# A change to a kernel

A Trainium2 kernel in raw Bass. Each change is traced through the code before it is run; then its result is given, and at the end why.

## The inputs

From the reference program:

~~~python
D_MODEL = 1024
BATCH = 1
SEQ = 256
DEPTH = 1
MOBA_HEAD_DIM = 64
MOBA_HEADS = (D_MODEL // 2) // MOBA_HEAD_DIM
MOBA_WIDTH = MOBA_HEADS * MOBA_HEAD_DIM
MOBA_BLOCK = 256
MOBA_TOPK = 3
Q_BLOCK = 128
GLA_HEADS = 4
GLA_VAL_DIM = (D_MODEL // 2) // GLA_HEADS
GLA_KEY_DIM = GLA_VAL_DIM // 2
GLA_VWIDTH = GLA_HEADS * GLA_VAL_DIM
GLA_KWIDTH = GLA_HEADS * GLA_KEY_DIM
GLA_GATE_RANK = 16
GLA_GATE_TAU = 16.0
GLA_CHUNK = 64
MIX_WIDTH = MOBA_WIDTH + GLA_VWIDTH
IN_COLS = 3 * MOBA_WIDTH + 2 * GLA_KWIDTH + 2 * GLA_VWIDTH + GLA_GATE_RANK
D_FF = 256 * ((8 * D_MODEL // 3 + 255) // 256)
CONV_WIDTH = 3
ROPE_THETA = 10000.0
EPS = 1e-6
CHUNK = 64
D_FF_2 = 2816
FFN_RES_WEIGHT = 0.5
ADA_SUBLAYERS = 3
ADA_WIDTH = ADA_SUBLAYERS * 3 * D_MODEL
MLA_HEADS = 8
MLA_Q_RANK = 256
MLA_KV_RANK = 128
MLA_NOPE = 64
MLA_ROPE = 32
MLA_V = 64
CA_HEADS = 8
CA_HEAD_DIM = 64
CA_LEFT_CHUNKS = 8
CA_BAND = CA_LEFT_CHUNKS + 1
MAX_REL_DIST = 256
CA_WIDTH = CA_HEADS * CA_HEAD_DIM
def setup_inputs(seed=0):
    out = dict(first_inputs(seed))
    for name, value in second_inputs(seed + 1).items():
        if name != "x":
            out[name + "_2"] = value
    return out
def setup_inputs(seed=0):
    import zlib
    import numpy as np
    out = dict(_drawn_inputs(seed))
    spreads = {}
    factors = {'attn_norm_g': 2.708,
     'b_gate': 3.076,
     'gla_norm_g': 6.217,
     'ffn_norm_g': 3.948,
     'conv_b': 3.994,
     'final_norm_g': 2.769,
     'mla_q_norm_2': 8.0,
     'mla_kv_norm_2': 3.218,
     'rel_bias_2': 4.312,
     'ffn2_norm_2': 3.782}
    for name, (base, spread) in spreads.items():
        noise = np.random.default_rng([zlib.crc32(name.encode()), seed]).standard_normal(out[name].shape)
        drawn = base * np.exp(spread * noise) if base else spread * noise
        out[name] = __import__('jax').numpy.asarray(drawn.astype(out[name].dtype))
    for name, factor in factors.items():
        out[name] = (out[name] * factor).astype(out[name].dtype)
    return out
~~~

## The kernel

This version passes the check below. Parts that the changes do not touch are left out, as marked.

~~~python
from contextlib import ExitStack
import numpy as np
import concourse.bass as bass
from concourse import mybir
P = 128
D = 1024
S = 256
KC = D // P
DFF = 2816
FT = DFF // P
HALF = 1024
NSLOT = 4
# ... lines 13 to 17 left out
LEVELS = 7
# ... lines 19 to 30 left out
C_BR = C_IN2 + 18
# ... lines 32 to 52 left out
def build(nc, w, ada_w, x_in, cols_in, tab_in, gmask_in, glr_in, gup_in, bias_in, c_in, pos_in, out):
# ... lines 54 to 60 left out
    with ExitStack() as ctx:
        sb = lambda name, shape, dt=F32: ctx.enter_context(nc.sbuf_tensor(name, shape, dt))
        sem = lambda name: ctx.enter_context(nc.semaphore(name))
# ... lines 64 to 67 left out
        xn = sb("xn", [P, KC, S])
# ... lines 69 to 76 left out
        ident = sb("ident", [P, P])
# ... lines 78 to 81 left out
        def phase(names, early=()):
            made = {}
            def place(tensors):
                guards = [nc.sbuf_tensor(n, s, d) for n, s, d in tensors]
                for (n, _, _), g in zip(tensors, guards):
                    made[n] = g.__enter__()
                return reversed(guards)
            kept = place(names[:-1])
            for g in place(early):
                g.__exit__(None, None, None)
            for g in place(names[-1:]):
                g.__exit__(None, None, None)
            for g in kept:
                g.__exit__(None, None, None)
            return made
        ffn = phase([("act_hi", [P, FT, S], F32R), ("act_lo", [P, FT, S], F32R), ("cv", [P, 2, 2, S], F32),
                     ("sg", [P, 2, S], F32), ("av", [P, 2, S], F32), ("ada_raw", [P, 4, HALF], F32),
# ... lines 99 to 117 stand in the diff
                   early=[("lat", [P, 3, S], F32), ("latsq", [P, 3, S], F32), ("cqh", [P, 3, S], F32R), ("cql", [P, 3, S], F32R)])
        ps = ctx.enter_context(nc.psum_tensor("ps", [P, 8, 512], F32))
# ... lines 120 to 125 left out
        bank_free = [sem("bank0_free"), sem("bank1_free")]
        pick_ready, mean_ready, consts_ready, pool_zero = sem("pick_ready"), sem("mean_ready"), sem("consts_ready"), sem("pool_zero")
# ... lines 128 to 136 left out
        glr_done, glr_sb, gup_done, z_done, ls_done = map(sem, ("glr_done", "glr_sb", "gup_done", "z_done", "ls_done"))
        rot_done, rope_done = map(sem, ("rot_done", "rope_done"))
        lv_d, lv_e, lv_q, lv_k, lv_full, lv_copied = map(sem, ("lv_d", "lv_e", "lv_q", "lv_k", "lv_full", "lv_copied"))
        go_full, go_sq, go_ss, go_sd, go_rstd, go_spread, gr_silu, go_v, yg_hi, yg_ready = map(
            sem, ("go_full", "go_sq", "go_ss", "go_sd", "go_rstd", "go_spread", "gr_silu", "go_v", "yg_hi", "yg_ready"))
        at_s, at_m, at_e, at_n, at_t, at_p0, at_p1, at_o, at_yh, at_y = map(
            sem, ("at_s", "at_m", "at_e", "at_n", "at_t", "at_p0", "at_p1", "at_o", "at_yh", "at_y"))
        lat_sq, lat_ss, lat_sd, lat_v, lat_hi, lat_ready2, uq_full = map(
            sem, ("lat_sq", "lat_ss", "lat_sd", "lat_v", "lat_hi", "lat_ready2", "uq_full"))
        pe_rot, pe_done, br_used, br_done, mh_ready, ml_ready, bm_ready = map(
            sem, ("pe_rot", "pe_done", "br_used", "br_done", "mh_ready", "ml_ready", "bm_ready"))
# ... lines 148 to 161 left out
        def later(a, l):
            if l >= LEVELS:
                return a
            if len(a.shape) == 2:
                return a.rearrange("p (m two q) -> p m two q", two=2, q=1 << l)[:, :, 1, :]
            return a.rearrange("p h (m two q) -> p h m two q", two=2, q=1 << l)[:, :, :, 1, :]
        def down_out(ft):
            return ps[:, 4 + ft // 2, (ft % 2) * S:(ft % 2) * S + S] if ft < KC - 1 else ps[:, 3, 0:S]
        class Own:
            def __init__(self, eng, s):
                self.eng, self.s, self.n = eng, s, 0
            def mark(self, ins):
                ins.then_inc(self.s, 1)
                self.n += 1
# ... lines 176 to 202 left out
        def _(pool):
            own = Own(pool, own_pool)
            for j, n in enumerate((D, 256, 128)):
# ... lines 206 to 209 left out
            own.mark(pool.memset(ident[:, :], 0.0))
            own.wait()
# ... lines 212 to 219 stand in the diff
            own.wait()
            for h in range(4):
                pool.memset(b1["g_pick"][32 * h:32 * h + 1, h, :], 1.0).then_inc(pick_ready, 1)
            pool.wait_ge(pick_ready, 4)
            for l in range(LEVELS + 1):
                pool.wait_ge(lv_e, l + 1)
                if l == 0:
# ... lines 227 to 235 stand in the diff
            mod_cols = mod[:, :, :].rearrange("p a b -> p (a b)")
            def move_sum(n, k):
                pool.wait_ge(ada_used, n + 1)
                pool.tensor_copy(mod_cols[:, ds(n, 1)], ada_col[:, k:k + 1]).then_inc(ada_moved, 1)
            def mult_ada(i, k, load=True):
# ... lines 241 to 244 left out
                pool.tensor_tensor(ada_mul[:, k % 2, :], ada_raw[:, k, :], cact[:, :], ALU.mult).then_inc(ada_mult, 1)
# ... lines 246 to 261 left out
            for k in range(2):
                move_sum(NADA - 2 + k, k)
# ... lines 264 to 272 stand in the diff
            ins.then_inc(bm_ready, 1)
        @block.tensor
        def _(pe):
            def three(o, lh, ll, rh, rl, start, stop):
                pe.matmul(o, lh, rh, start=start, stop=False, skip_group_check=True)
                pe.matmul(o, lh, rl, start=False, stop=False, skip_group_check=True)
                return pe.matmul(o, ll, rh, start=False, stop=stop, skip_group_check=True)
            def keep_clock(bank, n):
# ... lines 281 to 288 left out
            def first_two(c, x_wait, between=None):
                u, h = bank_use(c), 2 * c
                if c:
                    for j in range(2):
                        pe.wait_ge(bank_free[(u + j) % 2], (u + j) // 2)
                keep_clock(u % 2, IDLE)
                pe.wait_ge(lo_ready, h + 2)
                for kc in range(4):
                    if kc in [k0 for k0, _ in NEXT]:
                        pe.wait_ge(xl_ready, x_wait + 1 + [k0 for k0, _ in NEXT].index(kc))
# ... lines 299 to 311 left out
            def chunk(c, i=0, tokens_out=False, halves=(0, 1)):
# ... lines 313 to 315 left out
                if halves[0] == 0 and not (isinstance(i, int) and u + 2 * i < 2):
                    pe.wait_ge(bank_free[b], u // 2 + i)
                for half in halves:
                    h = 2 * c + half
                    pe.wait_ge(lo_ready, h + 1 + 4 * i)
                    for k in range(4):
# ... lines 322 to 326 left out
                        for f in range(2):
# ... lines 328 to 331 left out
                            pe.matmul(o, al[:, kc, a], w_hi[:, slot(h), wcol], start=False, stop=False, skip_group_check=True)
                            m = pe.matmul(o, ah[:, kc, a], w_lo[:, slot(h), wcol], start=False, stop=last, skip_group_check=True)
                    m.then_inc(half_used, 1)
            def norm_part(n, j, bank=2, gain=False):
                if not gain:
                    pe.wait_ge(sq_done, len(DONE) * (n - (n > 2)) + j + 1)
                for k in range(DONE[j][0], sum(DONE[j])):
                    m = pe.matmul(ps[:, bank, 0:S], gmean[:, k, :] if gain else mean[:, 0, :], xn[:, k, :],
# ... lines 340 to 365 stand in the diff
                pe.wait_ge(at_p0, g + 1)
                pe.wait_ge(at_p1, g + 1)
# ... lines 368 to 376 stand in the diff
                evacuated(pe, c)
                pe.matmul(ps[:, 2 + c, :], table("perm64", P), b1["qraw"][:, c % 2, :], start=True, stop=True).then_inc(rot_done, 1)
            def level(l):
# ... lines 380 to 398 stand in the diff
                    for v in range(2):
                        chunk(c0 + 2 + v, i=i)
            def down_half(h, rh, rl, i=0, start=False, ends_att=False):
                pe.wait_ge(lo_ready, h + 1 + 4 * i)
                for ft in range(KC):
                    wc = slice(ft * P, ft * P + P)
                    if ends_att and ft == 4:
                        pe.wait_ge(at_y, 4)
# ... lines 407 to 474 left out
            chunk(7, tokens_out=True, halves=(0,))
# ... lines 476 to 488 stand in the diff
                else:
                    pe.wait_ge(lv_copied, 17)
                    evacuated(pe, 9)
                    for h in range(4):
                        o = (h % 2) * S
                        pe.matmul(ps[:, 2 + h // 2, o:o + S], b1["gv"][:, 0, h * P:h * P + P], b1["AT0"][:, h, :],
                                  start=h % 2 == 0, stop=False, skip_group_check=True)
                        m = pe.matmul(ps[:, 2 + h // 2, o + P:o + S], b1["gv"][:, 1, h * P:h * P + P], b1["AT1"][:, h, :],
                                      start=False, stop=True, skip_group_check=True)
                        if h % 2:
                            m.then_inc(go_full, 1)
                chunk(c, tokens_out=c < 10, halves=(1,))
                if g == 0:
                    evacuated(pe, 7)
                if g == 3:
                    for h in range(4):
                        pe.wait_ge(go_sq, h // 2 + 1)
                        m = pe.matmul(ps[32 * h:32 * h + 32, 2, 0:S], mean[:, 2, 0:32], b1["g_sd"][:, h, :], start=True, stop=True,
                                      skip_group_check=True)
# ... lines 508 to 511 left out
            pe.wait_ge(at_y, 3)
# ... lines 513 to 540 left out
            pe.matmul(ps[:, 3, 0:S], table("perm32", P), b2["kpr"][:, :], start=True, stop=True).then_inc(pe_rot, 1)
# ... lines 542 to 546 left out
            for j in range(5):
                u = bank_use(C_UQ) + j
                pe.wait_ge(bank_free[u % 2], u // 2)
# ... lines 550 to 562 left out
            for j in range(2):
                pe.wait_ge(bank_free[(u + j) % 2], (u + j) // 2)
                a = slice(j * P, j * P + P)
                o = ps[:, (u + j) % 2, :]
                s_ = slot(h + 2)
                pe.matmul(o, b2["cqh"][:, 2, a], w_hi[:, s_, 0:512], start=True, stop=False)
                pe.matmul(o, b2["cql"][:, 2, a], w_hi[:, s_, 0:512], start=False, stop=False)
# ... lines 570 to 578 stand in the diff
                att_o(g, b2["pt2"], b2["v2"] if g < 8 else b2["cav"])
            chunk(C_CAV, tokens_out=True, halves=(0,))
            evacuated(pe, bank_use(C_UQ) + 2)
            pe.wait_ge(pe_done, 1)
            pe.matmul(ps[:, 3, :], table("perm32", P), b2["qpr"][:, :], start=True, stop=True).then_inc(pe_rot, 1)
            chunk(C_CAV, tokens_out=True, halves=(1,))
            chunk(C_CAV + 1, tokens_out=True, halves=(0,))
            pe.wait_ge(pe_done, 2)
# ... lines 587 to 601 left out
            for n in range(4):
                br, c = n // 2, C_BR + n
                if n % 2 == 0:
                    pe.wait_ge(at_y, 8 + 4 * br)
# ... lines 606 to 629 left out
        def _(act):
# ... lines 631 to 656 left out
            def norm_hi(m):
                for j, k in enumerate(NEXT):
                    act.wait_ge(xt_ready, len(NEXT) * m + j + 1)
                    f(tiles(xh, k), tiles(xn, k), ACT.Copy).then_inc(xh_ready, 1)
            def norm_mod_hi(m, sub):
                act.wait_ge(mod_ready, 1 if sub == 0 else 2)
                for j, k in enumerate(NEXT):
# ... lines 664 to 669 left out
                    f(tiles(xh, k), tiles(xn, k), ACT.Copy).then_inc(xh_ready, 1)
            def full(c):
                act.wait_ge(half_used, 2 * c + 2 + (c in FIRST))
                return bank_use(c) % 2
            def bank2(b):
                return ps[:, b, :].rearrange("p (a n) -> p a n", a=2)
# ... lines 676 to 679 left out
            def att_exp(g, sm, st):
                act.wait_ge(at_m, g + 1)
                r = sm[:, g % 2, :]
                for j in range(4):
                    a = slice(j * P, j * P + P) if j < 2 else slice(256 + (j - 2) * S, 256 + (j - 2) * S + S)
                    ins = f(r[:, a], r[:, a], ACT.Exp, bias=st[:, g % 2, 0, j:j + 1], accum_out=st[:, g % 2, 1, j:j + 1])
# ... lines 686 to 698 stand in the diff
                own.wait()
                f(b1["E"][:, l % 2, :, :], b1["E"][:, l % 2, :, :], ACT.Exp, scale=-1.0 / 16).then_inc(lv_e, 1)
# ... lines 701 to 721 left out
            def ada_sum(base, n, i=0):
# ... lines 723 to 726 left out
                f(ada_mul[:, n % 2, :], ada_mul[:, n % 2, :], ACT.Copy, accum_out=ada_col[:, n % 2:n % 2 + 1]).then_inc(ada_used, 1)
# ... lines 728 to 768 left out
            act.wait_ge(pool_zero, 1)
            act.wait_ge(glr_done, 1)
            f(b1["glr"][0:16, :], ps[0:16, 3, 0:S], ACT.Copy).then_inc(glr_sb, 1)
# ... lines 772 to 779 stand in the diff
            for ht in range(2):
# ... lines 781 to 791 stand in the diff
                    act.wait_ge(rope_done, c - 3)
                f(b1["qraw"][:, c % 2, :], ps[:, b, :], ACT.Copy).then_inc(bank_free[b], 1)
            def vals(dst, c, cc):
                b = full(c)
                f(dst[:, :, cc * 256:cc * 256 + 256], bank2(b), ACT.Copy).then_inc(bank_free[b], 1)
            def gr_evac(c, cc):
                b = full(c)
                f(b1["gr"][:, 2 * cc:2 * cc + 2, :], bank2(b), ACT.Copy).then_inc(bank_free[b], 1)
# ... lines 800 to 852 left out
            f(sd[:, 1, :], sd[:, 1, :], ACT.Sqrt, bias=epsc[:, 1:2]).then_inc(sd_done, 1)
# ... lines 854 to 865 left out
            f(b2["latsq"][:, 0:2, :], bank2(b), ACT.Square).then_inc(bank_free[b], 1)
# ... lines 867 to 869 left out
            f(b2["kpr"][:, :], ps[:, b, S:2 * S], ACT.Copy).then_inc(bank_free[b], 1)
            hi(C_IN2 + 3)
            b = full(C_IN2 + 2)
            f(b2["caq"][:, 0:2, :], bank2(b), ACT.Copy).then_inc(bank_free[b], 1)
            hi(C_IN2 + 4)
            act.wait_ge(lat_ss, 1)
            f(b2["l_sd"][:, :, :], bank2(2), ACT.Sqrt, bias=epsc[:, 0:1]).then_inc(lat_sd, 1)
            b = full(C_IN2 + 3)
            f(b2["caq"][:, 2:4, :], bank2(b), ACT.Copy).then_inc(bank_free[b], 1)
# ... lines 879 to 890 stand in the diff
                b = (u0 + j) % 2
                if j < 4:
                    act.wait_ge(uq_full, j + 1)
                else:
                    full(C_UQ)
                if j == 0:
                    f(b2["qn"][:, 0:2, :], bank2(b), ACT.Copy).then_inc(bank_free[b], 1)
                    hi(C_UV, halves=(1,))
# ... lines 899 to 905 stand in the diff
                b = (u0 + j) % 2
                if j == 0:
                    act.wait_ge(uq_full, 5)
                else:
                    full(C_UV)
                f(b2["v2"][:, j, :], ps[:, b, :], ACT.Copy).then_inc(bank_free[b], 1)
# ... lines 912 to 916 left out
            for c in range(8):
# ... lines 918 to 925 left out
                f(b2["th"][:, 2 * c:2 * c + 2, :], bank2(b), ACT.Tanh, scale=0.5).then_inc(bank_free[b], 1)
            for c in range(4):
                hi(C_BR + c + 1)
            for p in range(4):
                act.wait_ge(br_done, p + 1)
                f(pair(xh, p), pair(xn, p), ACT.Copy).then_inc(mh_ready, 1)
# ... lines 932 to 944 left out
        def _(dve):
# ... lines 946 to 956 left out
            def norm_plain(n, m, gain, nxt):
# ... lines 958 to 960 left out
                for j, (k0, n_) in enumerate(NEXT):
                    for k in range(k0, k0 + n_):
                        ins = v.scalar_tensor_tensor(out=xn[:, k, :], in0=X[:, k, :], scalar=col(gain, k), in1=rstd[:, :], op0=ALU.mult, op1=ALU.mult)
# ... lines 964 to 975 left out
            def norm_in_place(n, gain):
                rstd_of(n)
                for p in range(4):
                    for k in (2 * p, 2 * p + 1):
                        ins = v.scalar_tensor_tensor(out=X[:, k, :], in0=X[:, k, :], scalar=col(gain, k), in1=rstd[:, :], op0=ALU.mult, op1=ALU.mult)
# ... lines 981 to 1004 left out
            def full(c):
                dve.wait_ge(half_used, 2 * c + 2)
                return bank_use(c) % 2
# ... lines 1008 to 1012 left out
            def add_down(n, c_end, gate):
                for j, (k0, n_) in enumerate(DONE):
# ... lines 1015 to 1018 left out
                    for k in range(k0, k0 + n_):
                        src = down_out(k)
                        if gate is not None:
                            ins = v.scalar_tensor_tensor(out=X[:, k, :], in0=src, scalar=mod[:, gate, 16 + k:17 + k], in1=X[:, k, :],
                                                         op0=ALU.mult, op1=ALU.add)
                        elif n_ == 1:
                            ins = v.tensor_tensor(X[:, k, :], src, X[:, k, :], ALU.add)
                    if gate is None and n_ == 2:
                        ins = v.tensor_tensor(tiles(X, (k0, 2)), ps[:, 4 + k0 // 2, :].rearrange("p (a n) -> p a n", a=2), tiles(X, (k0, 2)), ALU.add)
# ... lines 1028 to 1056 left out
            def rope(c):
                evacuated(dve, c)
                rt = b1["rt"]
                if c == 2:
                    dve.wait_ge(tab_landed, 16)
                else:
                    dve.wait_ge(rope_done, c - 2)
                two = lambda ap: ap.rearrange("p (a n) -> p a n", a=2)
                v.tensor_tensor(two(rt[:, 0, :]), two(b1["qraw"][:, c % 2, :]), over(table("cos", S), 2), ALU.mult)
# ... lines 1066 to 1079 stand in the diff
                s = st[:, g % 2, 0, :]
# ... lines 1081 to 1089 stand in the diff
                v.tensor_reduce(s[:, 2:4], s1, AX.X, ALU.max, negate=True).then_inc(at_m, 1)
            def att_norm(g, sm, st):
                r = sm[:, g % 2, :]
                dve.wait_ge(at_e, g + 1)
                own.mark(v.reciprocal(st[:, g % 2, 2, :], st[:, g % 2, 1, :]))
                own.wait()
                for j in range(4):
                    a = slice(j * P, j * P + P) if j < 2 else slice(256 + (j - 2) * S, 256 + (j - 2) * S + S)
                    ins = v.tensor_scalar(r[:, a], r[:, a], st[:, g % 2, 2, j:j + 1], None, ALU.mult)
# ... lines 1099 to 1108 stand in the diff
                if l >= 2:
                    dve.wait_ge(lv_k, l - 1)
# ... lines 1111 to 1113 left out
                E = b1["E"][:, l % 2, :, :].rearrange("p a (m q) -> p (a m) q", q=2 * p)
                ref = G[:, :, p - 1:p].to_broadcast([P, 2 * S // (2 * p), 2 * p])
                v.tensor_tensor(E, G, ref, ALU.subtract).then_inc(lv_d, 1)
            def level_q(l):
                dve.wait_ge(lv_e, l + 1)
                if l >= 2:
                    dve.wait_ge(lv_full, 2 * (l - 1))
                v.tensor_tensor(later(b1["QL"][:, l % 2, :, :], l), later(b1["gq"][:, :, :], l), later(b1["E"][:, l % 2, :, :], l),
# ... lines 1122 to 1128 stand in the diff
                    dve.wait_ge(lv_full, n + 1)
                    if n >= 2:
                        dve.wait_ge(lv_copied, n - 1)
# ... lines 1132 to 1138 stand in the diff
                        if l < LEVELS:
                            dst, mask = later(dst, l), later(mask, l)
                            src = src.rearrange("p h (m q) -> p h m q", q=1 << l)
                        v.copy_predicated(dst, mask, src).then_inc(lv_copied, 1)
            def up_step(conv, fi, c, j, i=0):
# ... lines 1144 to 1147 left out
                if conv:
                    dve.wait_ge(cv_base, n)
                    src = lambda t2, k: ps[:, b, t2 * S:t2 * S + S - k]
                    tap = lambda t2, k: cols[:, ds(i * 2 + (COL["conv_w"] + 44 * (2 - k) + j + FT * t2), 1)]
                    y = lambda t2, k: cv[:, vv, t2, k:S]
                    for t2 in range(2):
                        v.scalar_tensor_tensor(out=y(t2, 1), in0=src(t2, 1), scalar=tap(t2, 1), in1=y(t2, 1), op0=ALU.mult, op1=ALU.add).then_inc(cv_own, 1)
                    for t2 in range(2):
                        dve.wait_ge(cv_own, 3 * (j + 1) + 6 * i - 2 + t2)
                        ins = v.scalar_tensor_tensor(out=y(t2, 2), in0=src(t2, 2), scalar=tap(t2, 2), in1=y(t2, 2), op0=ALU.mult, op1=ALU.add)
                        ins.then_inc(cv_gate if t2 == 0 else bank_free[b], 1)
                    lo(c + 2, i=i, halves=(0,))
                    dve.wait_ge(bank_free[b], u // 2 + 1 + i)
                    dve.wait_ge(sg_done, n)
                    v.tensor_tensor(av[:, vv, :], sg[:, vv, :], cv[:, vv, 1, :], ALU.mult).then_inc(cv_own, 1)
# ... lines 1163 to 1198 left out
            def ada_mod(s0, n, gate_scale):
                m = mod[:, s0:s0 + n, :].rearrange("p a b -> p (a b)")
                dve.wait_ge(ada_moved, 24 if s0 == 0 else NADA)
                own.mark(v.tensor_tensor(m, m, cols[:, COL["b_ada"] + 24 * s0:COL["b_ada"] + 24 * (s0 + n)], ALU.add))
                own.wait()
                for s in range(s0, s0 + n):
                    g = COL[("f1_g", "mix_g", "f2_g")[s]]
                    own.mark(v.scalar_tensor_tensor(out=modA[:, s, :], in0=mod[:, s, 8:16], scalar=1.0, in1=cols[:, g:g + KC], op0=ALU.add, op1=ALU.mult))
                    if s == 0:
                        own.wait()
                        g = COL["fin1_g"]
                        v.tensor_tensor(modA[:, s, :], modA[:, s, :], cols[:, g:g + KC], ALU.mult)
                    ins = v.tensor_scalar(mod[:, s, 16:24], mod[:, s, 16:24], gate_scale, None, ALU.mult)
                ins.then_inc(mod_ready, 1)
            norm_plain(0, 0, "attn_g", 1)
# ... lines 1214 to 1220 stand in the diff
            for ht in range(2):
                ins = v.tensor_tensor_scan(b1["G"][:, ht, :], b1["E"][:, 1, 0, :], b1["E"][:, 0, ht, :], 0.0, ALU.mult, ALU.add)
            own.mark(ins)
# ... lines 1224 to 1278 left out
            for j in range(2):
                a = b1["og"][:, 2 * j:2 * j + 2, :]
                dve.wait_ge(go_spread, j + 1)
                for h in (2 * j, 2 * j + 1):
                    ins = v.scalar_tensor_tensor(out=b1["og"][:, h, :], in0=b1["og"][:, h, :], scalar=col("gla_g", h),
# ... lines 1284 to 1287 left out
                v.tensor_tensor(a, a, b1["gr"][:, 2 * j:2 * j + 2, :], ALU.mult).then_inc(go_v, 1)
# ... lines 1289 to 1303 left out
            own.mark(v.reciprocal(lsd[:, :, :], lsd[:, :, :]))
            own.wait()
            for j in range(3):
                ins = v.scalar_tensor_tensor(out=lat[:, j, :], in0=lat[:, j, :], scalar=col("q_g", j) if j < 2 else col("kv_g"),
                                             in1=lsd[:, j // 2, :], op0=ALU.mult, op1=ALU.mult)
            ins.then_inc(lat_v, 1)
            lo(C_IN2 + 5)
# ... lines 1311 to 1335 stand in the diff
            dve.wait_ge(pe_rot, 2)
            dve.wait_ge(pe_done, 1)
            two = lambda ap: ap.rearrange("p (a n) -> p a n", a=2)
            own.mark(v.tensor_tensor(two(b2["rt2"][:, :]), two(ps[:, 3, :]), over(sin2[:, :], 2), ALU.mult))
            own.mark(v.tensor_tensor(two(b2["qpr"][:, :]), two(b2["qpr"][:, :]), over(cos2[:, :], 2), ALU.mult))
            own.wait()
            v.tensor_tensor(b2["qpe"][:, :, :], two(b2["qpr"][:, :]), two(b2["rt2"][:, :]), ALU.add).then_inc(pe_done, 1)
# ... lines 1343 to 1363 left out
            def merge_lo(p):
                dve.wait_ge(mh_ready, p + 1)
                v.tensor_tensor(pair(xl, p), pair(xn, p), pair(xh, p).bitcast(F32), ALU.subtract).then_inc(ml_ready, 1)
            for n in range(4):
                c, br, cc = C_BR + n, n // 2, n % 2
                lo(c + 1)
                dve.wait_ge(half_used, 2 * c + 2)
# ... lines 1371 to 1377 stand in the diff
                        v.tensor_tensor(xn[:, k:k + 2, :], xn[:, k:k + 2, :], dst, ALU.add).then_inc(br_done, 1)
                if n == 2:
# ... lines 1380 to 1486 left out
~~~

## The check

Each version is built for the chip and then run in the instruction-level simulator with its race detector on. The run must end, and the outputs must be finite and agree with the reference within bounds. A version can fail by a data race, a semaphore race, a deadlock, NaN or inf, wrong values, a read of memory that it has not written, or a refusal by the build. The simulator fills memory that was never written with NaN and refuses most reads of bytes that still belong to an earlier tile.

## Change 1, to the kernel above

~~~diff
--- before.py
+++ after.py
@@ -99,19 +99,19 @@
                      ("ada_mul", [P, 2, HALF], F32), ("cact", [P, HALF], F32), ("gmean", [P, KC, P], F32), ("gsq", [P, KC], F32),
                      ("ada_col", [P, 2], F32), ("posi", [P, S], I32)])
         act_hi, act_lo, cv, sg, av, ada_raw, ada_mul, cact, gmean, gsq, ada_col, posi = ffn.values()
-        b1 = phase([("qT", [P, 4, S], F32), ("kz", [P, 2, 4, S], F32), ("mv", [P, 2, 512], F32),
-                    ("gv", [P, 2, 512], F32), ("gq", [P, 2, S], F32), ("gkz", [P, 2, 2, S], F32),
+        b1 = phase([("qT", [P, 4, S], F32), ("kT", [P, 4, S], F32), ("mv", [P, 2, 512], F32),
+                    ("gv", [P, 2, 512], F32), ("gq", [P, 2, S], F32), ("gk", [P, 2, S], F32),
                     ("gr", [P, 4, S], F32), ("G", [P, 2, S], F32), ("E", [P, 2, 2, S], F32),
-                    ("QL", [P, 2, 2, S], F32), ("KL", [P, 2, 2, 2, S], F32), ("AT0", [P, 4, S], F32),
+                    ("QL", [P, 2, 2, S], F32), ("KL", [P, 2, 2, S], F32), ("AT0", [P, 4, S], F32),
                     ("AT1", [P, 4, P], F32), ("og", [P, 4, S], F32), ("qraw", [P, 2, 2 * S], F32),
                     ("rt", [P, 2, 2 * S], F32), ("glr", [P, S], F32), ("w_glr", [P, 128], F32),
                     ("w_gup", [P, S], F32), ("gmask", [P, 8, P], I32), ("g_sd", [P, 4, S], F32),
                     ("yh1", [P, 8, S], F32R), ("yl1", [P, 8, S], F32R), ("sm1", [P, 2, 768], F32),
                     ("pt1", [P, 2, 768], F32), ("st1", [P, 2, 3, 4], F32),
                     ("g_rstd", [P, S], F32), ("g_pick", [P, 4, P], F32)])
-        b2 = phase([("qn", [P, 4, S], F32), ("qpe", [P, 2, S], F32), ("nz", [P, 2, 4, S], F32),
-                    ("kpz", [P, 4, S], F32), ("v2", [P, 2, 512], F32), ("caq", [P, 4, S], F32),
-                    ("caz", [P, 2, 4, S], F32), ("cav", [P, 2, 512], F32), ("l_sd", [P, 2, S], F32), ("kpr", [P, S], F32), ("qpr", [P, 2 * S], F32),
+        b2 = phase([("qn", [P, 4, S], F32), ("qpe", [P, 2, S], F32), ("nk", [P, 4, S], F32),
+                    ("kpe", [P, S], F32), ("v2", [P, 2, 512], F32), ("caq", [P, 4, S], F32),
+                    ("cak", [P, 4, S], F32), ("cav", [P, 2, 512], F32), ("l_sd", [P, 2, S], F32), ("kpr", [P, S], F32), ("qpr", [P, 2 * S], F32),
                     ("rt2", [P, 2 * S], F32), ("yh2", [P, 8, S], F32R), ("yl2", [P, 8, S], F32R),
                     ("sm2", [P, 2, 768], F32), ("pt2", [P, 2, 768], F32), ("st2", [P, 2, 3, 4], F32),
                     ("bm", [P, 8, S], F32), ("th", [P, 16, S], F32)],
@@ -212,8 +212,6 @@
             pool.affine_select(out=ident[:, :], in_=ident[:, :], compare_op=ALU.not_equal, fill=1.0, base=0,
                                pattern=[[-1, P]], channel_multiplier=1).then_inc(consts_ready, 1)
             pool.memset(b1["glr"][:, :], 0.0).then_inc(pool_zero, 1)
-            pool.memset(b1["gkz"][:, :, :, :], 0.0).then_inc(pool_zero, 1)
-            pool.memset(b1["kz"][:, :, :, :], 0.0).then_inc(pool_zero, 1)
             pool.memset(b1["AT0"][:, :, :], 0.0).then_inc(pool_zero, 1)
             pool.memset(b1["AT1"][:, :, :], 0.0).then_inc(pool_zero, 1)
             own.mark(pool.memset(b1["g_pick"][:, :, :], 0.0))
@@ -227,9 +225,7 @@
                     evacuated(pool, 1)
                 if l >= 2:
                     pool.wait_ge(lv_full, 2 * (l - 1))
-                for par in range(2):
-                    ins = pool.tensor_tensor(b1["KL"][:, l % 2, par, :, :], b1["gkz"][:, par, :, :], b1["E"][:, l % 2, :, :], ALU.mult)
-                ins.then_inc(lv_k, 1)
+                pool.tensor_tensor(b1["KL"][:, l % 2, :, :], b1["gk"][:, :, :], b1["E"][:, l % 2, :, :], ALU.mult).then_inc(lv_k, 1)
             def load_ada(n, k):
                 src = ada_w[n, :, :] if isinstance(n, int) else ada_w[ds(n, 1), :, :].rearrange("a p n -> (a p) n")
                 pool.dma_start(ada_raw[:, k, :], src).then_inc(ada_landed[k], 16)
@@ -264,9 +260,6 @@
             pool.wait_ge(mod_ready, 2)
             pool.wait_ge(half_used, 2 * C_IN2)
             pool.dma_start(b2["bm"][:, :, :], bias_in).then_inc(bias_landed, 16)
-            pool.memset(b2["nz"][:, :, :, :], 0.0).then_inc(pool_zero, 1)
-            pool.memset(b2["kpz"][:, :, :], 0.0).then_inc(pool_zero, 1)
-            pool.memset(b2["caz"][:, :, :, :], 0.0).then_inc(pool_zero, 1)
             pool.wait_ge(bias_landed, 16)
             for h in range(8):
                 ins = pool.tensor_tensor(b2["bm"][:, h, :], b2["bm"][:, h, :], table("chunked", S), ALU.add)
@@ -340,26 +333,33 @@
                                   start=k == 0, stop=k == KC - 1, skip_group_check=True)
                 if j == len(DONE) - 1:
                     m.then_inc(ss_done, 1)
-            def att_s(g, q, kz, pe_q=None, pe_k=None):
+            def att_s(g, q, kt, pe_q=None, pe_k=None):
                 a = 4 + 2 * (g % 2)
                 if g >= 2:
                     pe.wait_ge(at_y, g - 1)
                 t4 = g % 4
-                for hh in range(2):
-                    h = 2 * t4 + hh
-                    for (o, qs, n) in ((ps[:, a, hh * P:hh * P + P], 0, P), (ps[:, a + 1, hh * S:hh * S + S], P, S)):
-                        m = pe.matmul(o, q[:, t4, qs:qs + P], kz[:, hh, t4, 0:n], start=True, stop=pe_q is None)
-                        if pe_q is not None:
-                            m = pe.matmul(o, pe_q[:, h // 4, qs:qs + P], pe_k[:, h % 4, 0:n], start=False, stop=True)
+                blocks = ((0, 0, P), (P, P, S))
+                for o, qs, n in blocks:
+                    for hh in range(2):
+                        row = slice(64 * hh, 64 * hh + 64)
+                        m = pe.matmul(ps[:, a + hh, o:o + n], q[row, t4, qs:qs + P], kt[row, t4, 0:n], start=o == 0, stop=pe_q is None and o > 0,
+                                      skip_group_check=True)
+                if pe_q is not None:
+                    for o, qs, n in blocks:
+                        for hh in range(2):
+                            h = 2 * t4 + hh
+                            row = slice(32 * (h % 4), 32 * (h % 4) + 32)
+                            m = pe.matmul(ps[:, a + hh, o:o + n], pe_q[row, h // 4, qs:qs + P], pe_k[row, 0:n], start=False, stop=o > 0,
+                                          skip_group_check=True)
                 m.then_inc(at_s, 1)
             def att_t(g, sm):
                 a = 4 + 2 * (g % 2)
                 r = sm[:, g % 2, :]
                 pe.wait_ge(at_n, g + 1)
                 for hh in range(2):
-                    pe.transpose(ps[:, a + 1, hh * S:hh * S + P], r[:, hh * P:hh * P + P], ident[:, :])
-                    pe.transpose(ps[:, a + 1, hh * S + P:hh * S + S], r[:, 256 + hh * S:256 + hh * S + P], ident[:, :])
-                    m = pe.transpose(ps[:, a, hh * P:hh * P + P], r[:, 256 + hh * S + P:256 + hh * S + S], ident[:, :])
+                    pe.transpose(ps[:, a + hh, 0:P], r[:, hh * P:hh * P + P], ident[:, :])
+                    pe.transpose(ps[:, a + hh, P:S], r[:, 256 + hh * S:256 + hh * S + P], ident[:, :])
+                    m = pe.transpose(ps[:, a + hh, S:S + P], r[:, 256 + hh * S + P:256 + hh * S + S], ident[:, :])
                 m.then_inc(at_t, 1)
             def att_o(g, pt, v):
                 a = 4 + 2 * (g % 2)
@@ -368,9 +368,9 @@
                 for hh in range(2):
                     h = 2 * (g % 4) + hh
                     o = slice(64 * hh, 64 * hh + 64)
-                    pe.matmul(ps[o, a, 256:512], v[:, 0, h * 64:h * 64 + 64], pt[:, g % 2, hh * S:hh * S + S],
+                    pe.matmul(ps[o, a, 0:S], v[:, 0, h * 64:h * 64 + 64], pt[:, g % 2, hh * S:hh * S + S],
                               start=True, stop=False, skip_group_check=True)
-                    m = pe.matmul(ps[o, a, 384:512], v[:, 1, h * 64:h * 64 + 64], pt[:, g % 2, 512 + hh * P:512 + hh * P + P],
+                    m = pe.matmul(ps[o, a, P:S], v[:, 1, h * 64:h * 64 + 64], pt[:, g % 2, 512 + hh * P:512 + hh * P + P],
                                   start=False, stop=True, skip_group_check=True)
                 m.then_inc(at_o, 1)
             def rot(c):
@@ -380,19 +380,29 @@
                 if l <= LEVELS:
                     pe.wait_ge(lv_q, l + 1)
                     pe.wait_ge(lv_k, l + 1)
-                K = (lambda par, ht, a: b1["KL"][:, l % 2, par, ht, a]) if l <= LEVELS else (lambda par, ht, a: b1["gkz"][:, par, ht, a])
-                Q = (lambda ht, a: later(b1["QL"][:, l % 2, ht, a], l)) if l <= LEVELS else (lambda ht, a: b1["gq"][:, ht, a])
+                K = (lambda row, ht, a: b1["KL"][row, l % 2, ht, a]) if l <= LEVELS else (lambda row, ht, a: b1["gk"][row, ht, a])
+                Q = (lambda row, ht, a: later(b1["QL"][row, l % 2, ht, a], l)) if l <= LEVELS else (lambda row, ht, a: b1["gq"][row, ht, a])
+                rows = (slice(0, 64), slice(64, P))
+                lo_, hi_ = slice(0, P), slice(P, S)
+                if l == LEVELS:
+                    pe.wait_ge(lv_copied, 14)
+                    for ht in range(2):
+                        for par in range(2):
+                            m = pe.matmul(ps[:, 2 + par, ht * P:ht * P + P], K(rows[par], ht, lo_), Q(rows[par], ht, hi_), start=True, stop=True)
+                    m.then_inc(lv_full, 1)
+                    return
                 w = P // 2 if l < LEVELS else P
-                lo_, hi_ = slice(0, P), slice(P, S)
-                for i, (ks, qs) in enumerate([(lo_, hi_)] if l == LEVELS else [(lo_, lo_), (hi_, hi_)]):
-                    n = (2 * l + i if l < LEVELS else 2 * LEVELS + (0 if l == LEVELS else 1 + i))
-                    bank = 2 + i
-                    before = {0: n - 2, 1: n - 2}[i] if l <= LEVELS else (15 - 1 if i == 0 else 13)
-                    if before >= 0:
-                        pe.wait_ge(lv_copied, before + 1)
-                    for h in range(4):
-                        m = pe.matmul(ps[:, bank, h * w:h * w + w], K(h % 2, h // 2, ks), Q(h // 2, qs), start=True, stop=True)
-                    m.then_inc(lv_full, 1)
+                before = 2 * l - 1 if l < LEVELS else 2 * LEVELS + 1 - 1
+                if l:
+                    pe.wait_ge(lv_copied, before + 1)
+                for turn in range(2):
+                    for ht in range(2):
+                        for i, half in enumerate((lo_, hi_)):
+                            par = (i + turn) % 2
+                            h = 2 * ht + par
+                            m = pe.matmul(ps[:, 2 + i, h * w:h * w + w], K(rows[par], ht, half), Q(rows[par], ht, half), start=True, stop=True)
+                            if turn and ht:
+                                m.then_inc(lv_full, 1)
             def ffn_up(f, c0, x_wait):
                 first_two(c0, x_wait)
                 with pe.Fori(0, FT // 2 - 1) as i:
@@ -476,13 +486,13 @@
             level(3)
             chunk(7, tokens_out=True, halves=(1,))
             pe.wait_ge(rope_done, 4)
-            att_s(0, b1["qT"], b1["kz"])
+            att_s(0, b1["qT"], b1["kT"])
             level(4)
             for g in range(4):
                 c = 8 + g
                 chunk(c, tokens_out=c < 10, halves=(0,))
                 if g < 3:
-                    att_s(g + 1, b1["qT"], b1["kz"])
+                    att_s(g + 1, b1["qT"], b1["kT"])
                 att_t(g, b1["sm1"])
                 if g < 3:
                     level(5 + g)
@@ -570,9 +580,9 @@
                 m = pe.matmul(o, b2["cqh"][:, 2, a], w_lo[:, s_, 0:512], start=False, stop=True)
                 m.then_inc(*((uq_full, 1) if j < 1 else (half_used, 2)))
             def mla_s(g):
-                att_s(g, b2["qn"], b2["nz"], b2["qpe"], b2["kpz"])
+                att_s(g, b2["qn"], b2["nk"], b2["qpe"], b2["kpe"])
             def ca_s(g):
-                att_s(g, b2["caq"], b2["caz"])
+                att_s(g, b2["caq"], b2["cak"])
             def s2(g):
                 (mla_s if g < 8 else ca_s)(g)
             def o2(g):
@@ -686,13 +696,11 @@
                 ins.then_inc(at_e, 1)
             def att_pt(g, pt):
                 act.wait_ge(at_t, g + 1)
-                f(pt[:, g % 2, 0:512], ps[:, 5 + 2 * (g % 2), :], ACT.Copy).then_inc(at_p0, 1)
+                a = 4 + 2 * (g % 2)
+                f(pt[:, g % 2, 0:512].rearrange("p (a n) -> p a n", a=2), ps[:, a:a + 2, 0:S], ACT.Copy).then_inc(at_p0, 1)
             def att_yh(g, yh, k):
                 act.wait_ge(at_o, g + 1)
-                f(yh[:, k, :], ps[:, 4 + 2 * (g % 2), 256:512], ACT.Copy).then_inc(at_yh, 1)
-            def padded(dst, k, b):
-                f(dst[0:64, 0, k:k + 2, :], bank2(b)[0:64, :, :], ACT.Copy)
-                return f(dst[64:P, 1, k:k + 2, :], bank2(b)[64:P, :, :], ACT.Copy)
+                f(yh[:, k, :], ps[:, 4 + 2 * (g % 2), 0:S], ACT.Copy).then_inc(at_yh, 1)
             def level_e(l):
                 act.wait_ge(lv_d, l + 1)
                 own.mark(f(b1["E"][:, l % 2, :, :], b1["E"][:, l % 2, :, :], ACT.Abs))
@@ -772,8 +780,7 @@
             hi(2)
             f(b1["gq"][:, :, :], bank2(full(0)), ACT.Copy, scale=0.125).then_inc(bank_free[0], 1)
             hi(3, halves=(0,))
-            act.wait_ge(pool_zero, 2)
-            padded(b1["gkz"], 0, full(1)).then_inc(bank_free[1], 1)
+            f(b1["gk"][:, :, :], bank2(full(1)), ACT.Copy).then_inc(bank_free[1], 1)
             hi(3, halves=(1,))
             act.wait_ge(cols_landed, 16)
             act.wait_ge(gup_done, 1)
@@ -781,11 +788,11 @@
                 ins = f(b1["QL"][:, 0, ht, :], ps[:, 3, ht * S:ht * S + S], ACT.Identity, bias=col("b_gate", ht))
             ins.then_inc(z_done, 1)
             act.wait_ge(z_done, 1)
-            own.mark(f(b1["KL"][:, 0, 0, :, :], b1["QL"][:, 0, :, :], ACT.Abs))
+            own.mark(f(b1["KL"][:, 0, :, :], b1["QL"][:, 0, :, :], ACT.Abs))
             own.wait()
-            own.mark(f(b1["KL"][:, 0, 0, :, :], b1["KL"][:, 0, 0, :, :], ACT.Exp, scale=-1.0))
+            own.mark(f(b1["KL"][:, 0, :, :], b1["KL"][:, 0, :, :], ACT.Exp, scale=-1.0))
             own.wait()
-            f(b1["KL"][:, 0, 1, :, :], b1["KL"][:, 0, 0, :, :], ACT.Ln, bias=1.0).then_inc(ls_done, 1)
+            f(b1["KL"][:, 1, :, :], b1["KL"][:, 0, :, :], ACT.Ln, bias=1.0).then_inc(ls_done, 1)
             def qraw(c):
                 b = full(c)
                 if c >= 4:
@@ -879,12 +886,11 @@
             hi(C_IN2 + 5)
             act.wait_ge(lat_v, 1)
             f(b2["cqh"][:, :, :], b2["lat"][:, :, :], ACT.Copy).then_inc(lat_hi, 1)
-            act.wait_ge(pool_zero, 8)
             b = full(C_IN2 + 4)
-            padded(b2["caz"], 0, b).then_inc(bank_free[b], 1)
+            f(b2["cak"][:, 0:2, :], bank2(b), ACT.Copy).then_inc(bank_free[b], 1)
             hi(C_UQ)
             b = full(C_IN2 + 5)
-            padded(b2["caz"], 2, b).then_inc(bank_free[b], 1)
+            f(b2["cak"][:, 2:4, :], bank2(b), ACT.Copy).then_inc(bank_free[b], 1)
             hi(C_UV, halves=(0,))
             u0 = bank_use(C_UQ)
             for j in (0, 2, 4):
@@ -899,7 +905,7 @@
                 elif j == 2:
                     f(b2["qpr"][:, :], ps[:, b, :], ACT.Copy).then_inc(bank_free[b], 1)
                 else:
-                    padded(b2["nz"], 2, b).then_inc(bank_free[b], 1)
+                    f(b2["nk"][:, 2:4, :], bank2(b), ACT.Copy).then_inc(bank_free[b], 1)
             u0 = bank_use(C_UV)
             for j in range(2):
                 hi(C_CAV, halves=(j,))
@@ -1066,14 +1072,9 @@
                 dve.wait_ge(rot_done, c - 1)
                 own.mark(v.tensor_tensor(two(rt[:, 1, :]), two(ps[:, 2 + c, :]), over(table("sin", S), 2), ALU.mult))
                 own.wait()
-                if c < 4:
-                    v.tensor_tensor(b1["qT"][:, 2 * (c - 2):2 * (c - 1), :], two(rt[:, 0, :]), two(rt[:, 1, :]), ALU.add).then_inc(rope_done, 1)
-                else:
-                    dve.wait_ge(pool_zero, 3)
-                    for par in range(2):
-                        a = slice(64 * par, 64 * par + 64)
-                        ins = v.tensor_tensor(b1["kz"][a, par, 2 * (c - 4):2 * (c - 3), :], two(rt[a, 0, :]), two(rt[a, 1, :]), ALU.add)
-                    ins.then_inc(rope_done, 1)
+                k = 2 * (c % 2)
+                dst = b1["qT"] if c < 4 else b1["kT"]
+                v.tensor_tensor(dst[:, k:k + 2, :], two(rt[:, 0, :]), two(rt[:, 1, :]), ALU.add).then_inc(rope_done, 1)
             def att_mask(g, sm, st, scale, mask):
                 a = 4 + 2 * (g % 2)
                 r = sm[:, g % 2, :]
@@ -1081,9 +1082,9 @@
                 dve.wait_ge(at_s, g + 1)
                 s0 = r[:, 0:256].rearrange("p (a n) -> p a n", a=2)
                 s1 = r[:, 256:768].rearrange("p (a n) -> p a n", a=2)
-                v.scalar_tensor_tensor(out=s0, in0=ps[:, a, 0:256].rearrange("p (a n) -> p a n", a=2), scalar=scale, in1=mask(P, S),
+                v.scalar_tensor_tensor(out=s0, in0=ps[:, a:a + 2, 0:P], scalar=scale, in1=mask(P, S),
                                        op0=ALU.mult, op1=ALU.add)
-                own.mark(v.scalar_tensor_tensor(out=s1, in0=ps[:, a + 1, :].rearrange("p (a n) -> p a n", a=2), scalar=scale, in1=mask(0, S),
+                own.mark(v.scalar_tensor_tensor(out=s1, in0=ps[:, a:a + 2, P:P + S], scalar=scale, in1=mask(0, S),
                                                 op0=ALU.mult, op1=ALU.add))
                 own.wait()
                 v.tensor_reduce(s[:, 0:2], s0, AX.X, ALU.max, negate=True)
@@ -1099,10 +1100,11 @@
                 ins.then_inc(at_n, 1)
             def att_pt(g, pt):
                 dve.wait_ge(at_t, g + 1)
-                v.tensor_copy(pt[:, g % 2, 512:768], ps[:, 4 + 2 * (g % 2), 0:256]).then_inc(at_p1, 1)
+                a = 4 + 2 * (g % 2)
+                v.tensor_copy(pt[:, g % 2, 512:768].rearrange("p (a n) -> p a n", a=2), ps[:, a:a + 2, S:S + P]).then_inc(at_p1, 1)
             def att_y(g, yh, yl, k):
                 dve.wait_ge(at_yh, g + 1)
-                v.tensor_tensor(yl[:, k, :], ps[:, 4 + 2 * (g % 2), 256:512], yh[:, k, :].bitcast(F32), ALU.subtract).then_inc(at_y, 1)
+                v.tensor_tensor(yl[:, k, :], ps[:, 4 + 2 * (g % 2), 0:S], yh[:, k, :].bitcast(F32), ALU.subtract).then_inc(at_y, 1)
             causal = lambda a, b: over(table("causal", S)[:, a:b], 2)
             chunked = lambda a, b: over(table("chunked", S)[:, a:b], 2)
             def level_d(l):
@@ -1122,7 +1124,7 @@
                                 ALU.mult).then_inc(lv_q, 1)
             def level_copy(l):
                 if l == 0:
-                    dve.wait_ge(pool_zero, 5)
+                    dve.wait_ge(pool_zero, 3)
                     dve.wait_ge(gmask_landed, 16)
                 for i in range(1 if l == LEVELS else 2):
                     n = 2 * l + i if l <= LEVELS else 2 * LEVELS + 1 + i
@@ -1132,7 +1134,8 @@
                     w = P // 2 if l < LEVELS else P
                     src = ps[:, 2 + i, 0:4 * w].rearrange("p (h n) -> p h n", h=4)
                     if l == LEVELS:
-                        v.tensor_copy(b1["AT0"][:, :, P:S], src).then_inc(lv_copied, 1)
+                        v.tensor_copy(b1["AT0"][:, :, P:S].rearrange("p (t r) n -> p r t n", r=2),
+                                      ps[:, 2:4, 0:S].rearrange("p r (t n) -> p r t n", t=2)).then_inc(lv_copied, 1)
                     else:
                         dst = b1["AT0"][:, :, 0:P] if i == 0 else b1["AT1"][:, :, :]
                         mask = over(b1["gmask"][:, min(l, LEVELS), :], 4)
@@ -1214,7 +1217,7 @@
             lo(2)
             lo(3)
             dve.wait_ge(ls_done, 1)
-            own.mark(v.scalar_tensor_tensor(out=b1["E"][:, 0, :, :], in0=b1["QL"][:, 0, :, :], scalar=0.0, in1=b1["KL"][:, 0, 1, :, :],
+            own.mark(v.scalar_tensor_tensor(out=b1["E"][:, 0, :, :], in0=b1["QL"][:, 0, :, :], scalar=0.0, in1=b1["KL"][:, 1, :, :],
                                             op0=ALU.min, op1=ALU.subtract))
             own.mark(v.memset(b1["E"][:, 1, 0, :], 1.0))
             own.wait()
@@ -1311,25 +1314,18 @@
             dve.wait_ge(lat_hi, 1)
             v.tensor_tensor(b2["cql"][:, :, :], lat[:, :, :], b2["cqh"][:, :, :].bitcast(F32), ALU.subtract).then_inc(lat_ready2, 1)
             dve.wait_ge(pe_rot, 1)
-            dve.wait_ge(pool_zero, 8)
             dve.wait_ge(trig_done, 1)
             v.tensor_tensor(b2["rt2"][:, 0:S], b2["kpr"][:, :], cos2[:, :], ALU.mult)
             own.mark(v.tensor_tensor(b2["rt2"][:, S:2 * S], ps[:, 3, 0:S], sin2[:, :], ALU.mult))
             own.wait()
-            for j in range(4):
-                a = slice(32 * j, 32 * j + 32)
-                ins = v.tensor_tensor(b2["kpz"][a, j, :], b2["rt2"][a, 0:S], b2["rt2"][a, S:2 * S], ALU.add)
-            ins.then_inc(pe_done, 1)
+            v.tensor_tensor(b2["kpe"][:, :], b2["rt2"][:, 0:S], b2["rt2"][:, S:2 * S], ALU.add).then_inc(pe_done, 1)
             lo(C_UQ)
             lo(C_UV, halves=(0,))
             b = (bank_use(C_UQ) + 1) % 2
             dve.wait_ge(uq_full, 2)
             v.tensor_copy(b2["qn"][:, 2:4, :], ps[:, b, :].rearrange("p (a n) -> p a n", a=2)).then_inc(bank_free[b], 1)
             dve.wait_ge(uq_full, 4)
-            for par in range(2):
-                a = slice(64 * par, 64 * par + 64)
-                ins = v.tensor_copy(b2["nz"][a, par, 0:2, :], ps[a, b, :].rearrange("p (a n) -> p a n", a=2))
-            ins.then_inc(bank_free[b], 1)
+            v.tensor_copy(b2["nk"][:, 0:2, :], ps[:, b, :].rearrange("p (a n) -> p a n", a=2)).then_inc(bank_free[b], 1)
             lo(C_UV, halves=(1,))
             lo(C_CAV)
             lo(C_CAV + 1)
@@ -1371,7 +1367,7 @@
                 for f2 in range(2):
                     k = 4 * cc + 2 * f2
                     th = b2["th"][:, 8 * br + k:8 * br + k + 2, :]
-                    dst = xn[:, k:k + 2, :] if br == 0 else b2["caz"][:, cc, 2 * f2:2 * f2 + 2, :]
+                    dst = xn[:, k:k + 2, :] if br == 0 else b2[("nk", "cak")[cc]][:, 2 * f2:2 * f2 + 2, :]
                     v.scalar_tensor_tensor(out=dst, in0=th, scalar=1.0, in1=two(ps[:, 2 * (1 - cc) + f2, :]), op0=ALU.add, op1=ALU.mult).then_inc(br_used, 1)
                     if br == 1:
                         dve.wait_ge(br_used, 2 * n + f2 + 1)
~~~

### Trace

1. The diff in order.
 - Allocation: kz→kT, gkz→gk, KL loses an axis; nz→nk, kpz→kpe, caz→cak. Later offsets fall.
 - Pool: five zeroing memsets go; one KL multiply replaces two.
 - `att_s`: operands sliced by row, head hh in bank a+hh. `att_t`, `att_o`: new columns.
 - `level`: row slices, new order, new waits on `lv_copied`.
 - ACT: `att_pt` reads two banks; `att_yh` moves to 0:S; `padded` goes; Ln scratch is `KL[:, 1]`.
 - DVE: rope into kT, `att_mask`, `att_pt`, `att_y`, `pool_zero` 3, level copy, kpe, nk, branch destinations.

2. Is `pool_zero` still consistent? Pool increments for glr, AT0 and AT1, reaching 3. ACT waits for 1, covering glr; DVE waits for 3 at level 0, covering AT0 and AT1. The waits for 2, 3 and 8 covered only padding memsets that are gone. The count closes.

3. Do the new buffers have writers before readers? gk is written whole by ACT with `bank_free[1]`, and Pool calls `evacuated(pool, 1)` before l = 0. kT halves 0:2 and 2:4 come from c = 4 and 5, and `rope_done` 4 precedes `att_s`. nk[0:2] comes from DVE, nk[2:4] from ACT, cak from two ACT copies, kpe from one DVE add with `pe_done`. All 128 partitions are written, so no NaN source remains. For branch 1, nk and cak hold [P, 4, S], and `2*f2` selects pairs 0:2 and 2:4.

4. Scratch in KL: `KL[:, 0]` holds Abs and Exp, `KL[:, 1]` holds Ln, and DVE reads `KL[:, 1, :, :]` after `ls_done`. Pool overwrites slot 1 only after `lv_e` 2, downstream of that DVE read through E, `lv_d` and `lv_e`. Closed.

5. `level` by hand. l = 0: no wait on `lv_copied`; turn 0 writes bank 2 with rows 0–63 and bank 3 with rows 64–127 for both ht; turn 1 swaps them. Two `lv_full` increments follow, bank 2 before bank 3. l = 3 waits `lv_copied` 6, meaning both copies of level 2. l = 7 waits 14, writes ps[:, 2+par, ht*P], increments once to 15. l = 8 waits 15 and ends at 17. DVE waits n+1, so counts agree and no cycle appears. The l = 7 copy maps bank r, column block t to head 2t+r, matching h = 2·ht+par.

6. Row tiles at the turn change: the Trainium skill's page on PSUM says different row tiles may not write one bank at once, and software must keep them apart. Turn 1's first matmul (rows 64–127, bank 2) reuses the rows of the preceding matmul, which is later than the last bank 2 write of turn 0. Matmuls complete in program order, so that pair closes.

7. `att_s` arithmetic: o = 0 has `start=True`, clearing the bank's bits; columns 128:384 then overwrite through clear bits. Rope terms use `start=False` and add on both ranges. Row 32·(h%4) of kpe matches the old nonzero rows of kpz. Values agree. `stop` is absent for columns 0:128, a flag with no hardware effect.

8. Row tiles in `att_s` with rope, t4 = 0: M2 writes bank a+1 from rows 64–127 (n = 256); M3 writes bank a from rows 0–31; M4 writes bank a+1 from rows 32–63. M4 shares no rows with M2. M2 began just after M1, so overlap is narrow at most. For t4 = 1, rows 64–95 and 96–127 both follow M2's rows. This stays a possible conflict, not a certain one.

9. Score layout: `att_mask` reads 0:P and P:P+S of both banks, as written. `att_t` puts block 0 in 0:S and the corner in S:S+P; `att_o` consumes pt 512+hh·P likewise. Columns 0:S of bank a are overwritten after `at_p0` and `at_p1`, so no transposed data is lost.

10. Who reads the transposes, and when? ACT: `act.wait_ge(at_t, g + 1)` then `ps[:, a:a + 2, 0:S]`. DVE: `dve.wait_ge(at_t, g + 1)` then `ps[:, a:a + 2, S:S + P]`. For g = 0 both read banks 4 and 5; for g = 1 both read 6 and 7. Before, ACT read bank 5+2·(g%2) whole and DVE read bank 4+2·(g%2). Does anything order the two? `at_p0` and `at_p1` are awaited by PE only, in `att_o`; neither reader waits on the other.

11. The Trainium skill's PSUM page states that ScalarE and VectorE reads of one bank and quadrant at once raise a collision, even at disjoint columns, and return wrong data. Both reads span all 128 partitions and are released by the same increment, so overlap is expected for every g where both engines are free. `att_y` is different: it waits `at_yh`, so those two reads are ordered.

12. Shifted offsets: ffn's ada_raw starts at byte 53248; rt now begins there, and og ends at 49152. The Pool gate before the ada loads is left out, so this cannot be decided. In b2, lat begins near 71776 over ada_mul, whose last uses precede `mod_ready` 2.

13. Weighing: counts, layouts, masks and values close. The certain fault is the unordered pair of reads in `att_pt` on both banks of each pair; the row-tile neighbour in step 8 ranks below it. The doubt is whether the detector reports two reads of disjoint columns. The forecast is a PSUM bank conflict, first at g = 0.

Verdict before the run: it fails with a data race (chance of passing: 45 in 100).

### Result

The version failed with a data race.

~~~text
PsumBankConflict: PSUM bank conflict (core 0): PE WRITE(ps) and the earlier PE WRITE(ps) both use PSUM bank 2, partitions 0-31, and nothing orders them: the earlier instruction is PE instruction #275 and engine PE is only synchronized with PE instructions through #223. PSUM collision: two Tensor Engine matmuls from different row tiles (stationary operands at SBUF partitions 0 and 64, tiling mode 64x128) write the same PSUM bank quadrant (partitions 0-127 and 0-127) without ordering. The PE array runs different row tiles of one tiling mode concurrently; on trn2 this is NRT error 1004 (PSUM_COLLISION) at 4 or more fp32 columns per matmul and silently wrong sums at 1-2 columns.
Prior Instruction I-619 :  PE Matmult out=[dt.float32@ps_set+1152:[[4096, 128], [1, 64]]] in=[dt.float32@QL_set+257:[[1024, 64], [2, 64]], dt.float32@KL_set+256:[[1024, 64], [1, 128]]] start_tensor_calc=True stop_tensor_calc=True tile_size=(64, 128) tile_position=(0, 0) 
Current Instruction I-621 :  PE Matmult out=[dt.float32@ps_set+1088:[[4096, 128], [1, 64]]] in=[dt.float32@QL_set+65537:[[1024, 64], [2, 64]], dt.float32@KL_set+65536:[[1024, 64], [1, 128]]] start_tensor_calc=True stop_tensor_calc=True tile_size=(64, 128) tile_position=(64, 0) 
~~~

## Trying a fix

The message names two PE writes to bank 2 in `level(0)`. I-619 writes ps+1152, which is bank 2 column 128, from KL+256 on rows 0-63: turn 0, `ht` 1, `i` 0. I-621 writes ps+1088, column 64, from rows 64-127: turn 1, `ht` 0. `par = (i + turn) % 2` moves each bank to the other row tile with no wait between the turns. Step 6 inferred safety from program order, but different row tiles run concurrently. The repair needs a completion wait between turns; a counter on the last turn 0 write of each bank keeps the head layout. In `att_pt`, ACT and DVE also read both banks of a pair unordered, released by one `at_t`, the hazard of step 10; giving each engine one bank separates them without a wait that could close a cycle.

~~~diff
--- before.py
+++ after.py
@@ -137,5 +137,5 @@
         glr_done, glr_sb, gup_done, z_done, ls_done = map(sem, ("glr_done", "glr_sb", "gup_done", "z_done", "ls_done"))
         rot_done, rope_done = map(sem, ("rot_done", "rope_done"))
-        lv_d, lv_e, lv_q, lv_k, lv_full, lv_copied = map(sem, ("lv_d", "lv_e", "lv_q", "lv_k", "lv_full", "lv_copied"))
+        lv_d, lv_e, lv_q, lv_k, lv_full, lv_copied, lv_turn = map(sem, ("lv_d", "lv_e", "lv_q", "lv_k", "lv_full", "lv_copied", "lv_turn"))
         go_full, go_sq, go_ss, go_sd, go_rstd, go_spread, gr_silu, go_v, yg_hi, yg_ready = map(
             sem, ("go_full", "go_sq", "go_ss", "go_sd", "go_rstd", "go_spread", "gr_silu", "go_v", "yg_hi", "yg_ready"))
@@ -369,7 +369,7 @@
                     h = 2 * (g % 4) + hh
                     o = slice(64 * hh, 64 * hh + 64)
-                    pe.matmul(ps[o, a, 0:S], v[:, 0, h * 64:h * 64 + 64], pt[:, g % 2, hh * S:hh * S + S],
+                    pe.matmul(ps[o, a, 0:S], v[:, 0, h * 64:h * 64 + 64], pt[:, g % 2, hh * 384:hh * 384 + S],
                               start=True, stop=False, skip_group_check=True)
-                    m = pe.matmul(ps[o, a, P:S], v[:, 1, h * 64:h * 64 + 64], pt[:, g % 2, 512 + hh * P:512 + hh * P + P],
+                    m = pe.matmul(ps[o, a, P:S], v[:, 1, h * 64:h * 64 + 64], pt[:, g % 2, hh * 384 + S:hh * 384 + 384],
                                   start=False, stop=True, skip_group_check=True)
                 m.then_inc(at_o, 1)
@@ -397,4 +397,6 @@
                     pe.wait_ge(lv_copied, before + 1)
                 for turn in range(2):
+                    if turn:
+                        pe.wait_ge(lv_turn, 2 * min(l, LEVELS) + 2)
                     for ht in range(2):
                         for i, half in enumerate((lo_, hi_)):
@@ -402,6 +404,6 @@
                             h = 2 * ht + par
                             m = pe.matmul(ps[:, 2 + i, h * w:h * w + w], K(rows[par], ht, half), Q(rows[par], ht, half), start=True, stop=True)
-                            if turn and ht:
-                                m.then_inc(lv_full, 1)
+                            if ht:
+                                m.then_inc(lv_full if turn else lv_turn, 1)
             def ffn_up(f, c0, x_wait):
                 first_two(c0, x_wait)
@@ -698,5 +700,5 @@
                 act.wait_ge(at_t, g + 1)
                 a = 4 + 2 * (g % 2)
-                f(pt[:, g % 2, 0:512].rearrange("p (a n) -> p a n", a=2), ps[:, a:a + 2, 0:S], ACT.Copy).then_inc(at_p0, 1)
+                f(pt[:, g % 2, 0:384], ps[:, a, 0:384], ACT.Copy).then_inc(at_p0, 1)
             def att_yh(g, yh, k):
                 act.wait_ge(at_o, g + 1)
@@ -1102,5 +1104,5 @@
                 dve.wait_ge(at_t, g + 1)
                 a = 4 + 2 * (g % 2)
-                v.tensor_copy(pt[:, g % 2, 512:768].rearrange("p (a n) -> p a n", a=2), ps[:, a:a + 2, S:S + P]).then_inc(at_p1, 1)
+                v.tensor_copy(pt[:, g % 2, 384:768], ps[:, a + 1, 0:384]).then_inc(at_p1, 1)
             def att_y(g, yh, yl, k):
                 dve.wait_ge(at_yh, g + 1)
~~~

Each two-turn level adds two to `lv_turn`: levels 0 to 6 wait for 2 to 14 and level 8 for 16, so every bank changes row tile only after its earlier writes complete. The `lv_full` count is unchanged. Both `pt` writers and `att_o` use 384 columns per head. Remaining risks are the row-tile change before the rope terms, in another tiling mode, and the shifted offsets beside left-out gates. A pass is somewhat more likely than not. Chance of passing: 66 in 100.

The patched version passed the check.

The pass confirms that the completion wait between the turns removes the reported conflict; the patched version was not run on a chip. The patch cures the fault by ordering every write of turn 1 after the completion of the writes of turn 0. The `att_pt` split by head passed with it and was not tested alone. Step 8's rope accesses in `att_s` stay as they were. The forecast's counts for level 8 rest on call sites in left-out lines.

## Why change 1 failed

The deciding rule is in the message and on the Trainium skill's PSUM page: different row tiles of one tiling mode must not write one bank and quadrant unordered. Before the change, zero-padded operands over all 128 partitions kept row tiles out of `level`.

On a chip the hazard is real for overlapping writes, and 64 columns exceed the error threshold of 4. Whether this pair would overlap is not run: the matmul between them uses I-621's rows, and the page says matmuls start and complete in program order.

The trace in hindsight. The forecast of a failure was right, but by a wrong cause: steps 10, 11 and 13 chose the two `att_pt` reads.

Step 6 reached the reported pair and is false at "so that pair closes". Program order of completion and one intervening matmul on the same rows are not an ordering for the checker.

Step 13 is false at "first at g = 0", and it leaves the pair of step 6 out. The stop came in `level(0)`, before `att_s(0)`.

The `att_pt` reads do share banks without order, as the PSUM page forbids. The failing run did not get that far, and the patched version gives each engine its own bank, so no run shows whether the check would have reported them. The accesses of step 8 are kept in the patched version, which passed.

Step 12 rested on left-out lines; the pass shows no fault from the shifted offsets.

To carry over. When full-height matmuls are split into row tiles, list for each PSUM bank and quadrant the row tiles of the matmuls that write it; two different row tiles of one tiling mode in that list are a conflict for the checker, even with another matmul between them, unless a semaphore wait, direct or through another engine, or an explicit drain orders the later write after the completion of the earlier one.
